# A change to a kernel

A Trainium2 kernel in raw Bass. Each change is traced through the code before it is run; then its result is given, and at the end why.

## The inputs

From the reference program:

~~~python
D_MODEL = 1024
BATCH = 1
SEQ = 256
DEPTH = 4
CHUNK = 64
N_MIXERS = 3
N_A = (DEPTH + 2) // 3
N_B = (DEPTH + 1) // 3
N_C = DEPTH // 3
D_FF = 2816
EPS = 1e-6
NEG_INF = -1e30
HEADS_A = 16
HEAD_DIM_A = D_MODEL // HEADS_A
LEFT_CHUNKS = 8
BAND = (LEFT_CHUNKS + 1) * CHUNK
REL_CLIP = 128
GMLP_CHUNK = 128
D_GATE = D_MODEL
GMLP_GROUPS = 8
GMLP_GROUP_DIM = D_GATE // GMLP_GROUPS
HEADS_C = 8
HEAD_DIM_C = D_MODEL // (2 * HEADS_C)
Q_BLOCK = 128
DEPTH_2 = 2
MEM_LEN = 256
NEG_INF_2 = -1e30
FORCE_SCORE = 1e4
CONV_CH = 512
CONV_WIDTH = 31
NSA_HEADS = 8
NSA_KV_GROUPS = 2
NSA_HEAD_DIM = 64
CMP_BLOCK = 32
CMP_STRIDE = 16
CMP_HIDDEN = 256
SLC_BLOCK = 64
N_SELECT = 16
WINDOW = 512
NSA_QBLOCK = 64
MLA_HEADS = 4
Q_RANK = 384
KV_RANK = 256
QK_NOPE = 128
QK_ROPE = 64
V_DIM = 128
ROPE_THETA = 10000.0
ATTN_QBLOCK = 128
REL_BUCKETS = 32
REL_MAX_DIST = 128
XATTN_HEADS = 4
XATTN_HEAD_DIM = 128
FFN_HIDDEN = -(-8 * D_MODEL // (3 * 256)) * 256
_drawn_inputs = setup_inputs
def setup_inputs(seed=0):
    out = dict(first_inputs(seed))
    for name, value in second_inputs(seed + 1).items():
        if name != "x":
            out[name + "_2"] = value
    return out
def setup_inputs(seed=0):
    import zlib
    import numpy as np
    out = dict(_drawn_inputs(seed))
    spreads = {}
    factors = {'b_ln_g': 3.661,
     'b_ln_b': 3.528,
     'rel_bias_2': 8.0,
     'norm_mix_2': 8.0,
     'norm_xattn_2': 8.0,
     'norm_mem_2': 8.0,
     'norm_ffn_2': 6.562,
     'norm_final_2': 2.704,
     'conv_b_2': 7.538,
     'conv_ln_g_2': 8.0,
     'conv_ln_b_2': 8.0,
     'cmp_pos_k_2': 8.0,
     'cmp_w1_k_2': 4.474,
     'cmp_b1_k_2': 8.0,
     'cmp_w2_k_2': 4.443,
     'cmp_b1_v_2': 8.0,
     'mla_norm_q_2': 8.0,
     'mla_norm_kv_2': 8.0}
    for name, (base, spread) in spreads.items():
        noise = np.random.default_rng([zlib.crc32(name.encode()), seed]).standard_normal(out[name].shape)
        drawn = base * np.exp(spread * noise) if base else spread * noise
        out[name] = jnp.asarray(drawn.astype(out[name].dtype))
    for name, factor in factors.items():
        out[name] = (out[name] * factor).astype(out[name].dtype)
    return out
~~~

## The kernel

This version passes the check below. Parts that the changes do not touch are left out, as marked.

~~~python
import math
from contextlib import ExitStack
import concourse.bass as bass
from concourse import mybir
F32 = mybir.dt.float32
F32R = mybir.dt.float32r
I32 = mybir.dt.int32
ALU = mybir.AluOpType
ACT = mybir.ActivationFunctionType
AX = mybir.AxisListType
P = 128
S = 256
# ... lines 13 to 33 left out
CMP_BLOCK = 32
CMP_STRIDE = 16
CMP_HIDDEN = 256
N_CMP = (S - CMP_BLOCK) // CMP_STRIDE + 1
# ... lines 38 to 56 left out
class Signal:
    def __init__(self, sem, reached, step=1):
        self.sem, self.reached, self.step, self.count = sem, reached, step, 0
    def next(self, key):
        self.count += self.step
        self.reached[key] = self.count
        return self.step
    def also(self, key):
        self.reached[key] = self.count
    def at(self, key):
        return self.reached.get(key, 1)
# ... lines 68 to 87 left out
        while bank in [self.which[(self.n + k) % len(self.which)] for k in range(n)]:
# ... lines 89 to 101 left out
def weight_chunks(w):
    out = []
    def cols(key, m, c0, n, each=256):
        for h, c in enumerate(range(c0, c0 + n, each)):
# ... lines 106 to 108 left out
    def rows(key, m, nk):
        n, total = m.shape[1], m.shape[0] // P
        for h, k0 in enumerate(range(0, total, nk)):
# ... lines 112 to 119 left out
        at = 0
# ... lines 121 to 124 left out
    def ffn(key, w_in, w_out):
        halves((key, "first"), w_in, (0, 256), (D_FF, 256))
        for g in range(1, GROUPS_F):
            for kind, c0 in (("gate", 0), ("up", D_FF)):
                halves((key, kind, g), w_in, (c0 + 256 + (g - 1) * 512, 512))
        rows((key, "out"), w_out, 2)
    for i in range(DEPTH):
        ffn(("ff1", i), w["ff1_w_in"][i], w["ff1_w_out"][i])
        kind, j = i % 3, i // 3
        win, wo = [("a_w_qkv", "a_w_o"), ("b_w_in", "b_w_o"), ("c_w_qkv", "c_w_o")][kind]
        for c in (2, 3, 0, 1) if kind == 1 else (4, 5, 0, 1, 2, 3):
            if kind == 1 or c >= 4:
                halves((("mix", i), "in", c), w[win][j], (c * 512, 512))
            else:
                cols((("mix", i), "in", c), w[win][j], c * 512, 512)
# ... lines 140 to 142 left out
    for l in range(DEPTH2):
        w_in = w["w_in_2"][l]
        L = ("l2", l)
# ... lines 146 to 148 left out
        for c in range(2):
            cols((*L, "glu", c), w_in, c * 512, 512)
# ... lines 151 to 170 left out
        cols((*L, "xk"), w["w_xkv_2"][l], 0, 512)
        halves((*L, "xv"), w["w_xkv_2"][l], (512, 512))
        cols((*L, "xq"), w["w_xq_2"][l], 0, 512)
# ... lines 174 to 181 left out
def build(nc, w, out, plan, stop=None):
    chunks = weight_chunks(w)
    chunk_index = {key: n for n, (key, _) in enumerate(chunks)}
# ... lines 185 to 188 left out
    for n, one in enumerate(whole):
# ... lines 190 to 193 left out
        high_in.append(None if one else turn_of % RING)
        high_after.append(None if one else ring_user.get(turn_of % RING))
        if not one:
            ring_user[turn_of % RING] = n
            turn_of += 1
    with ExitStack() as ctx:
        def sb(name, shape, dt=F32):
            return ctx.enter_context(nc.sbuf_tensor("sb_" + name, shape, dt))
        def signal(name, step=1):
# ... lines 203 to 207 left out
        lam = sb("lam", [P, 8])
# ... lines 209 to 226 left out
        tmp = sb("tmp", [P, 512])
        sc = sb("sc", [P, 3, 2 * S])
        prT = sb("prT", [P, 2, 2 * S])
        sums = sb("sums", [P, NT, 32])
        inv = sb("inv", [P, NT, 32])
# ... lines 232 to 316 left out
        hid_sums = tmp[:, :].rearrange("p (v n) -> p v n", v=2)
# ... lines 318 to 330 left out
        dve_read = signal("dve_read")
# ... lines 332 to 338 left out
        scored = signal("scored")
        maxed = signal("maxed")
        weighed = signal("weighed")
# ... lines 342 to 348 left out
        readers = (act_read, dve_read, maxed)
# ... lines 350 to 358 left out
        tile, row = 0, 0
# ... lines 360 to 395 left out
        gain_n = {key: n for n, (key, _) in enumerate(row_gains)}
# ... lines 397 to 403 left out
        for l in range(DEPTH2):
            stages += [("l2", l), ("xattn", l), ("ff3", l)]
# ... lines 406 to 416 left out
        def gain_before(st):
            kind, i = st
            return {"ff1": ("g", i, 0), "mix": ("g", i, 2), "ff2": ("g", i, 4), "l2": ("norm_mix_2", i),
                    "xattn": ("norm_xattn_2", i), "ff3": ("norm_ffn_2", i)}[kind]
# ... lines 421 to 426 left out
        def output(st, t, h):
            key = ((st, "y", h), t) if st[0] in ("mix", "l2") else ((st, "y"), t, h)
            return (SB, TB)[t].of(key), key
        def stage_of(key):
            if key[0] == "l2":
                return ("xattn", key[1]) if key[2] in ("xq", "xk", "xv", "xo") else ("l2", key[1])
# ... lines 433 to 436 left out
        def halves(n, cols=slice(0, SLOT)):
            return Split(ring_parts[:, high_in[n], cols], ring_parts[:, raw_in[n], cols])
# ... lines 439 to 445 left out
        last_chunk = max(n for n, (key, _) in enumerate(chunks) if stage_of(key) in stages)
# ... lines 447 to 449 left out
        def _(sp):
# ... lines 451 to 469 left out
            for n, (key, parts) in enumerate(chunks):
# ... lines 471 to 489 left out
        def settle(eng, ins, sig, key=None):
            ins.then_inc(sig.sem, sig.next(key if key is not None else ("n", sig.count)))
            eng.wait_ge(sig.sem, sig.count)
        def rev(table, t, kn):
            top = P * (t + 1)
            return table[..., top:top - kn:-1]
        def units_of(st):
            kind, i = st
            units = []
            if kind == "mix":
                for t in range(NT):
                    kn = P * (t + 1)
                    n = 1024 // kn
                    for s in (s0 + m + half for s0 in range(0, 16, n) for half in range(2) for m in range(0, n, 2)):
# ... lines 504 to 507 left out
                        if i % 3 == 2 and t == 0:
                            acc, c0 = (st, "map", s // 8, s % 2), (s % 8) // 2 * width
                        units.append(dict(
                            qk=[(qT[rows, s // 2, t * P:(t + 1) * P], kT[rows, s // 2, 0:kn])],
                            t=t, kn=kn, v=[v_rows[:, b, v0:v0 + width] for b in range(t + 1)],
                            acc=acc, c0=c0, width=width, col=s, head=s))
            elif kind == "l2":
                for t in range(NT):
                    for br in range(3):
                        for h in (range(NSA_HEADS) if t == 0 or br == 0 else (0, 1, 4, 5, 2, 3, 6, 7)):
# ... lines 518 to 520 left out
                            if br == 0:
                                kn = min(N_CMP, (P * (t + 1) - CMP_BLOCK) // CMP_STRIDE + 1)
                                k = kcT[rows, g * N_CMP:g * N_CMP + kn]
                                v = [vc[0:kn, g, :]]
                            else:
                                kn = P * (t + 1)
                                k = (kslcT if br == 1 else kwinT)[rows, 0:kn]
                                v = [vslc[:, b, g * DH:g * DH + DH] if br == 1 else
                                     vwin[:, b, g * DH:g * DH + DH] for b in range(t + 1)]
                            units.append(dict(qk=[(q, k)], t=t, kn=kn, v=v, br=br,
                                              acc=(st, "o", t, br), c0=h * DH, width=DH, col=br * 8 + h, head=h))
            elif kind == "mla":
                for t in range(NT):
                    for h in range(MLA_HEADS):
                        kn = P * (t + 1)
                        tok = slice(t * P, (t + 1) * P)
                        units.append(dict(
                            qk=[(qnT[:, h, tok], knT[:, h, 0:kn]), (qpz[:, h, tok], kpT[:, 0:kn])],
                            t=t, kn=kn, v=[vm[:, b, h * P:(h + 1) * P] for b in range(t + 1)],
                            acc=(st, "o", t, 0), c0=h * P, width=P, col=24 + h, head=h))
            elif kind == "xattn":
                for t in range(NT):
                    for h in range(X_HEADS):
                        units.append(dict(
                            qk=[(xqT[:, h, t * P:(t + 1) * P], xkT[:, h, :])], t=t, kn=S,
                            v=[xv[:, b, h * P:(h + 1) * P] for b in range(NT)],
                            acc=(st, "o", t, 0), c0=h * P, width=P, col=24 + h, head=h))
            for n, u in enumerate(units):
                u["first"] = n == 0 or not any(m["acc"] == u["acc"] for m in units[:n])
                u["last"] = not any(m["acc"] == u["acc"] for m in units[n + 1:])
                u["blocks"] = [(b * P, min(P, u["kn"] - b * P)) for b in range(len(u["v"]))]
            return units
        def groups_of(st):
            kind, i = st
            groups, units = [], units_of(st)
            following = groups_of(("mla", i)) if kind == "l2" else []
            while units:
                u = units[0]
                n = 4 if u["kn"] <= P else 2
                mine, units = units[:n], units[n:]
                h, kn = u["head"], u["kn"]
                if kind == "mix" and i % 3 == 0:
                    bias, scale = [rev(relA[:, h:h + 2 * n - 1:2, :], u["t"], kn)], DH ** -0.5
                elif kind == "mix":
                    scale = DH ** -0.5
                    bias = [rev(relC[:, m["head"] // 2:m["head"] // 2 + 1, :], u["t"], kn) for m in mine]
                elif kind == "l2" and u["br"] == 0:
                    top = P * (u["t"] + 1) - (CMP_BLOCK - 1)
                    bias, scale = [relN[:, h:h + n, top:top - CMP_STRIDE * (kn - 1) - 1:-CMP_STRIDE]], DH ** -0.5
                elif kind == "l2":
                    bias, scale = [rev(relN[:, h:h + n, :], u["t"], kn)], DH ** -0.5
                else:
                    line, scale = ((rev(causal, u["t"], kn), (NOPE + ROPE) ** -0.5) if kind == "mla" else (zeros, P ** -0.5))
                    bias = [line.unsqueeze(1).broadcast_to([P, n, kn])]
# ... lines 575 to 582 stand in the diff
            def arrived(key):
                n = chunk_index[key]
                if whole[n]:
                    pe.wait_ge(slot_loaded[n % LOADS].sem, slot_loaded[n % LOADS].at(key))
                else:
                    pe.wait_ge(low_ready.sem, low_ready.at(n))
            def mm(o, lhsT, rhs, start, stop):
                return nc.tensor.matmul(o, lhsT, rhs, start=start, stop=stop)
            def split_mm(o, lhsT, rhs, start, stop):
                for n, (a, b) in enumerate(three(lhsT, rhs)):
                    ins = mm(o, a, b, start and n == 0, stop and n == 2)
                return ins
            def pair_mm(o, src, weights, b, first, last, high, low, between=None):
                act_sig, act_key = high
                dve_sig, dve_key = low
                pair = (2 * b, 2 * b + 1)
                pe.wait_ge(act_sig.sem, act_sig.at(act_key))
                for k in pair:
                    mm(o, src(k).high, weights(k).high, first and k == pair[0], False)
                    mm(o, src(k).high, weights(k).low, False, False)
                if between:
                    between()
                pe.wait_ge(dve_sig.sem, dve_sig.at(dve_key))
                for k in pair:
                    ins = mm(o, src(k).low, weights(k).high, False, last and k == pair[1])
                return ins
            awaited = []
            def product(key, pairs, width, rows=P, c0=0, bank=None, done=True, between=None):
                o = (G.take(pe, key) if bank is None else bank)[0:rows, c0:c0 + width]
                for n, (lhsT, rhs) in enumerate(pairs):
# ... lines 613 to 616 left out
                    one = split_mm if type(lhsT) is Split else mm
                    ins = one(o, lhsT, rhs, n == 0, n == len(pairs) - 1)
                if done:
                    ins.then_inc(matmul_done.sem, matmul_done.next(key))
            def to_columns(key, one, nk, ready=None, nt=NT, take=G):
                banks = []
                for t in range(nt):
                    if ready:
                        pe.wait_ge(rows_ready.sem, rows_ready.at(ready(t)))
                    for b in range((nk + 1) // 2):
                        if t == 0:
                            banks.append(take.take(pe, (key, b)))
                        for kt in range(2 * b, min(2 * b + 2, nk)):
                            ins = one(banks[b][:, (kt % 2) * S + t * P:(kt % 2) * S + (t + 1) * P], t, kt)
                        if t == nt - 1:
                            ins.then_inc(transposed.sem, transposed.next((key, b)))
            def turned(src):
# ... lines 634 to 662 left out
            def first_rows(st, ckeys, key):
                n = (st, "norm")
                early = in_rows(st) and st != stages[0]
                for t in range(NT):
# ... lines 667 to 670 left out
                    for h, ckey in enumerate(ckeys):
# ... lines 672 to 692 left out
            def rows_gemm(ckeys, key, src, banks=None, before=None):
                if banks is None:
                    banks = [G.take(pe, (key, t)) for t in range(NT)]
                for h, ckey in enumerate(ckeys):
# ... lines 697 to 712 left out
            def merged_output(st, ckeys, between):
                banks = []
                for t in range(NT):
                    turned_tile((st, "mT"), t, merged, (OUTER, FOUR)[t])
                    banks.append([(SB, TB)[t].take(pe, ((st, "y", c), t)) for c in range(2)])
                    for h, ckey in enumerate(ckeys[:2]):
# ... lines 719 to 734 left out
            def branch_gemm(st, name, n, src, take, between=None, n_high=None):
                L, key = ("l2", st[1]), (st, "y" + name)
# ... lines 737 to 755 left out
            def tiled_output(st, turn_rest, take):
                ckeys = [(st, "out", c, h) for c in range(2) for h in range(2)]
                banks = []
                for t in range(NT):
# ... lines 760 to 764 left out
                    for h, ckey in enumerate(ckeys[:2]):
# ... lines 766 to 780 left out
            def wide_gemm(st, ckeys, key, src, between=None, second=None):
# ... lines 782 to 795 left out
                for n in range(together):
                    if between and n == 4:
                        between()
                    if second and n == 1:
                        second()
# ... lines 801 to 819 left out
            def ffn(st):
                first_rows(st, [(st, "first", h) for h in range(2)], lambda t: (st, "up", 0, t))
                for g in range(1, GROUPS_F):
                    for kind in ("gate", "up"):
                        banks = [G.take(pe, (st, kind, g, t)) for t in range(NT)]
                        for h in range(2):
                            ckey = (st, kind, g, h)
                            arrived(ckey)
                            s = view(ckey)
                            for t in range(NT):
# ... lines 830 to 832 left out
                                if h == 1:
                                    ins.then_inc(matmul_done.sem, matmul_done.next((st, kind, g, t)))
                            if h == 0:
                                ins.then_inc(matmul_done.sem, matmul_done.next((st, kind, g, "half")))
                            chunk_end[ckey] = (st, kind, g, 1 if h else "half")
                            if kind == "gate" and h == 0:
                                turned_hidden(st, g - 1, YB)
                wide_gemm(st[0], [(st, "out", m) for m in range(KF // 2)], (st, "y"), hidT, set_up if st == stages[0] else None,
                          lambda: turned_hidden(st, GROUPS_F - 1, G))
            def turned_hidden(st, g, banks):
                for t in range(NT):
                    pe.wait_ge(dve_read.sem, dve_read.at((st, "up", g, t)))
                for b in range(2 if g else 1):
                    bank = banks.take(pe, (st, "hid", g, b))
                    for c in range(2):
                        for t in range(NT):
                            ins = nc.tensor.transpose(bank[:, c * S + t * P:c * S + (t + 1) * P],
                                                      hid_f[:, t, (2 * b + c) * P:(2 * b + c + 1) * P], ident[:, :])
                    ins.then_inc(transposed.sem, transposed.next((st, "hid", g, b)))
            def attention(st, latent_inputs=None, tail=None, lead=None, lead_at=2):
                groups = groups_of(st)
                banks = {}
                for i in range(len(groups) + 3):
                    if lead and i == lead_at:
                        lead()
                    if i < len(groups):
                        g = groups[i]
                        if latent_inputs and g["of"] == "mla" and groups[i - 1]["of"] != "mla":
                            latent_inputs()
                        if g["place"] == 0:
                            pair = [SCORES.take(pe, (st, "s", i + m)) for m in range(2)]
                            for j in range(g["n"]):
# ... lines 865 to 885 stand in the diff
                        ins.then_inc(transposed.sem, transposed.next((st, "p", i - 2)))
                    if i >= 3:
                        g = groups[i - 3]
                        for acc in g["begins"]:
                            banks[acc] = SUMMED.take(pe, acc)
                        turned_by = act_read if g["copier"] == "act" else dve_read
                        pe.wait_ge(turned_by.sem, turned_by.at((st, "p", i - 3)))
                        for j, u in enumerate(g["units"]):
                            for b, (k0, n) in enumerate(u["blocks"]):
                                c = (j * g["blocks"] + b) * P
                                ins = mm(banks[u["acc"]][:, u["c0"]:u["c0"] + u["width"]], prT[0:n, (i - 3) % 2, c:c + P],
                                         u["v"][b], b == 0, b == len(u["blocks"]) - 1)
                        ins.then_inc(matmul_done.sem, matmul_done.next((st, "pv", i - 3)))
            def output_columns(st, nk):
                to_columns((st, "oT"), turned(lambda t, kt: o_rows[:, t, kt * P:(kt + 1) * P]), nk, lambda t: (st, "o", t))
                awaited.extend(((st, "oT"), b) for b in range(nk // 2))
            def mixer(st):
                i = st[1]
                if i % 3 == 1:
                    first_rows(st, [(st, "in", 2, h) for h in range(2)], lambda t: ((st, "in", 2), t))
                    for c in (3, 0, 1):
                        if c == 1:
                            pe.wait_ge(pool_step.sem, pool_step.at("spatial"))
                            to_columns((st, "ws"), turned(lambda t, kt: ws[:, kt, :]), GROUPS_B, nt=1, take=YB)
                        rows_gemm([(st, "in", c, h) for h in range(2)], (st, "in", c), hT)
# ... lines 911 to 936 left out
            def branches(st):
                l = st[1]
                L = ("l2", l)
                first_rows(st, [(*L, "rest", h) for h in range(2)], lambda t: ((st, "rest", 0), t))
                rows_gemm([(*L, "rest", "last", h) for h in range(2)], (st, "rest", 1), hT)
                def keys_and_tokens(ckey, names):
                    arrived(ckey)
                    s = view(ckey)
                    for h, name in enumerate(names):
# ... lines 946 to 952 left out
                for c in range(6):
                    banks = None
                    if c in (1, 2):
                        v = c - 1
                        pe.wait_ge(dve_read.sem, dve_read.at((st, "blk", v)))
                        hid_bank = YB.take(pe, (st, "hid sums", v))
                        banks = [G.take(pe, ((st, "merge", c), t)) for t in range(NT)]
                    def compress(h):
# ... lines 961 to 966 left out
                        key = (st, "hid sums", v) if h else (st, "hid half", v)
# ... lines 968 to 970 left out
                    if banks:
                        hid_bank = YB.take(pe, (st, "hid", v))
                        pe.wait_ge(dve_step.sem, dve_step.at("fold"))
                        pe.wait_ge(act_read.sem, act_read.at((st, "hid sums", v)))
# ... lines 975 to 986 left out
                    if c == 4:
                        to_columns((st, "latT"), turned(lambda t, kt: rest[:, t, R_CQ + kt * P:R_CQ + (kt + 1) * P]), 5,
# ... lines 989 to 1007 left out
                to_columns((st, "convT"), turned(lambda t, kt: xn[:, t, kt * P:(kt + 1) * P]), CT, lambda t: (st, "conv", t))
                arrived((*L, "ukv", 0))
                s = view((*L, "ukv", 0))
                for h in range(MLA_HEADS):
                    product((st, "kn", h), [(s[:, k, h * 256:h * 256 + P], oT[:, 3 + k, :]) for k in range(2)], S)
# ... lines 1013 to 1017 left out
                to_columns((st, "peT"), turned(lambda t, kt: rope_rows[:, t, kt * P:(kt + 1) * P]), 3, lambda t: (st, "rope"), take=TB)
                pe.wait_ge(dve_read.sem, dve_read.at((st, "vc", 1)))
                pe.wait_ge(act_read.sem, act_read.at((st, "kwin")))
                def latent_inputs():
# ... lines 1022 to 1025 left out
                    pe.wait_ge(act_read.sem, act_read.at((st, "kn", 3)))
                    pe.wait_ge(pool_step.sem, pool_step.at(("qpz", l)))
                def sparse_columns():
                    to_columns((st, "oT"), turned(lambda t, kt: o_rows[:, t, kt * P:(kt + 1) * P]), 4, lambda t: (st, "o", t), take=MIDDLE)
                def latent_columns():
                    to_columns((("mla", l), "oT"), turned(lambda t, kt: mla_rows[:, t, kt * P:(kt + 1) * P]), 4,
# ... lines 1032 to 1041 left out
            def memory(st):
                L = ("l2", st[1])
# ... lines 1044 to 1092 left out
            for st in stages:
                {"ff1": ffn, "ff2": ffn, "ff3": ffn, "mix": mixer, "l2": branches, "xattn": memory}[st[0]](st)
        @block.scalar
        def _(act):
# ... lines 1097 to 1167 left out
            def ffn(st):
                norm_high(st, 1)
                for t in range(NT):
                    ahead((st, "first", t))
# ... lines 1172 to 1203 left out
                    squares_free()
                    c = (2 * b + m) * P
                    ins = nc.scalar.activation(xn[:, 0, 512:640], o_rows[:, t, c:c + P], ACT.Square,
                                               accum_out=ssum[:, 2 * b + m:2 * b + m + 1])
                    ins.then_inc(squared.sem, squared.next((st, "subln", t, b)))
            def attention(st, lead=None):
                groups = groups_of(st)
                differential = st[0] == "mix" and st[1] % 3 == 2
                for i in range(len(groups) + 2):
                    if lead and i == 2:
                        lead()
                    if differential and i >= 5:
                        for _, name, *which in groups[i - 5]["ends"]:
                            if name == "o":
                                head_squares(st, *which)
                            elif which[1]:
                                for b in (2 * which[0], 2 * which[0] + 1):
                                    head_squares(st, 0, b)
                    if i >= 2 and groups[i - 2]["copier"] == "act":
                        g = groups[i - 2]
                        act.wait_ge(transposed.sem, transposed.at((st, "p", i - 2)))
                        if i >= 4:
                            act.wait_ge(matmul_done.sem, matmul_done.at((st, "pv", i - 4)))
                        copy(prT[0:g["rows"], i % 2, 0:g["width"]], TB.of((st, "p", i - 2))[0:g["rows"], 0:g["width"]]) \
# ... lines 1228 to 1239 stand in the diff
                    stage_before_ended(st)
                    act.wait_ge(lines_stored.sem, lines_stored.at("l"))
                    act.dma_start(relA, bass.AP(tensor=line_dram[i // 3].tensor, offset=0,
                                                ap=[[1, P], [3 * P, HEADS_A], [1, TW]])) \
                        .then_inc(table_loaded.sem, table_loaded.next(st))
                if i % 3 == 1:
                    stage_before_ended(st)
                    act.dma_start(ws, w["b_w_s"][0].rearrange("g t s -> t g s")) \
                        .then_inc(spatial_loaded.sem, spatial_loaded.next("ws"))
                norm_high(st, 1)
                if i % 3 == 1:
                    def spatial_columns():
                        for b in (0, 2):
                            act.wait_ge(transposed.sem, transposed.at(((st, "ws"), b)))
                            for kt in (2 * b, 2 * b + 1):
                                ins = copy(wsT[:, kt, :], G.of(((st, "ws"), b))[:, (kt % 2) * S:(kt % 2) * S + P])
                            ins.then_inc(act_read.sem, act_read.next(((st, "ws"), b)))
                    for c in (2, 3, 0, 1):
                        if c == 1:
                            spatial_columns()
                        for t in range(NT):
                            ahead((st, "in", c, t))
                            act.wait_ge(matmul_done.sem, matmul_done.at(((st, "in", c), t)))
                            if c == 2:
# ... lines 1264 to 1295 left out
            def branches(st):
                l = st[1]
                L = ("l2", l)
# ... lines 1299 to 1324 left out
                for t in range(NT):
                    act.wait_ge(dve_read.sem, dve_read.at(((st, "rest", 1), t)))
                    for n, (c0, c1) in enumerate(((R_CQ, R_CKV), (R_CKV, R_KPE))):
# ... lines 1328 to 1349 left out
                for c in range(6):
                    for key in gate_keys(L, c):
                        ahead(key)
                    if c in (1, 2):
                        v = c - 1
                        act.wait_ge(matmul_done.sem, matmul_done.at((st, "hid sums", v)))
                        copy(hid_sums[:, v, :], G.of((st, "hid sums", v))[:, 0:CMP_HIDDEN]) \
                            .then_inc(act_read.sem, act_read.next((st, "hid sums", v)))
# ... lines 1358 to 1369 left out
                nc.scalar.activation(lam[:, 7:8], lam[:, 6:7], ACT.Silu).then_inc(act_step.sem, act_step.next((st, "silu")))
# ... lines 1371 to 1386 left out
                for h in range(MLA_HEADS):
                    act.wait_ge(matmul_done.sem, matmul_done.at((st, "kn", h)))
                    copy(knT[:, h, :], G.of((st, "kn", h))[:, 0:S]).then_inc(act_read.sem, act_read.next((st, "kn", h)))
# ... lines 1390 to 1422 left out
            def memory(st):
                l = st[1]
                L = ("l2", l)
# ... lines 1426 to 1448 left out
            def set_up():
                gains_in(2)
                act.wait_ge(dve_step.sem, dve_step.at("lambda"))
                nc.scalar.activation(lam[:, 2:4], lam[:, 0:2], ACT.Exp).then_inc(act_step.sem, act_step.next("lambda"))
# ... lines 1453 to 1472 left out
            for st in stages:
                {"ff1": ffn, "ff2": ffn, "ff3": ffn, "mix": mixer, "l2": branches, "xattn": memory}[st[0]](st)
        @block.gpsimd
        def _(pool):
            def step(ins, key=None):
                settle(pool, ins, pool_step, key)
# ... lines 1479 to 1498 left out
            for st in stages:
                follows = norm_after(st)
                plain = bool(follows) and follows != "final" and in_rows(follows[0])
                kind, i = st
                if kind == "mix" and i % 3 == 1:
# ... lines 1504 to 1507 left out
                if kind == "mix" and i % 3 == 2:
# ... lines 1509 to 1517 left out
                if kind == "l2":
# ... lines 1519 to 1533 left out
                if kind == "xattn":
# ... lines 1535 to 1544 left out
        def _(dve):
            V = nc.vector
            def step(ins, key=None):
                settle(dve, ins, dve_step, key)
# ... lines 1549 to 1581 left out
            def turn(st, between=None):
# ... lines 1583 to 1586 left out
                for t in range(NT):
# ... lines 1588 to 1606 left out
                    for h in range(2):
# ... lines 1608 to 1613 left out
                        else:
                            dve.wait_ge(matmul_done.sem, matmul_done.at(key))
                            settle(dve, V.tensor_tensor(x[:, t, half], x[:, t, half], bank[:, :], ALU.add), dve_read, key)
# ... lines 1617 to 1661 left out
            def ffn(st):
                norm_low(st, 1)
                row_mean(st, 1)
                for t in range(NT):
                    ahead((st, "first", t))
# ... lines 1667 to 1678 left out
                        dve.wait_ge(act_read.sem, act_read.at((st, "gate", g, t)))
                        dve.wait_ge(matmul_done.sem, matmul_done.at((st, "up", g, t)))
                        V.scalar_tensor_tensor(hid_f[:, t, :], G.of((st, "up", g, t))[:, :], row_factor_of(st, t), silu[:, t, :],
                                               ALU.mult, ALU.mult) \
                            .then_inc(dve_read.sem, dve_read.next((st, "up", g, t)))
                    if st == stages[0] and g in (1, 2):
                        (set_up_lines if g == 1 else set_up_angles)()
                for m in range(KF // 2 - 1):
                    ahead((st, "out", m))
                    if m == 0:
                        hidden_low(st, GROUPS_F - 1)
                    if m == 4 and st == stages[0]:
                        set_up_rest()
                turn(st)
            def hidden_low(st, g):
                for b in range(2 if g else 1):
                    dve.wait_ge(act_step.sem, act_step.at((st, "hid", g, b)))
                    k = 2 * (2 * g - 1 + b) if g else 0
                    V.tensor_tensor(hidT.low[:, k:k + 2, :], G.of((st, "hid", g, b))[:, :].rearrange("p (c s) -> p c s", c=2),
                                    hidT.high[:, k:k + 2, :].bitcast(F32), ALU.subtract) \
                        .then_inc(dve_read.sem, dve_read.next((st, "hid", g, b)))
            def attention(st, evacuate, tail=None, lead=None):
                groups = groups_of(st)
                for i in range(len(groups) + 4):
                    if lead and i == 2:
# ... lines 1704 to 1718 stand in the diff
                        if i >= 4:
                            dve.wait_ge(matmul_done.sem, matmul_done.at((st, "pv", i - 4)))
                        V.tensor_copy(prT[0:g["rows"], i % 2, 0:g["width"]], TB.of((st, "p", i - 2))[0:g["rows"], 0:g["width"]]) \
                            .then_inc(dve_read.sem, dve_read.next((st, "p", i - 2)))
                    if i >= 4 and groups[i - 4]["ends"]:
                        dve.wait_ge(matmul_done.sem, matmul_done.at((st, "pv", i - 4)))
                        for acc in groups[i - 4]["ends"]:
                            evacuate(acc, G.of(acc))
                    if tail and i == len(groups) + 2:
                        tail()
            def heads(bank, n):
                return bank[:, :].rearrange("p (h d) -> p h d", h=n)
            def spread(a, width):
                return a.unsqueeze(2).broadcast_to([a.shape[0], a.shape[1], width])
            def even(st, n, c0, rows=o_rows):
                def f(acc, bank):
                    _, _, t, b = acc
                    cols = slice(c0 + b * n, c0 + (b + 1) * n)
                    step(V.reciprocal(inv[:, t, cols], sums[:, t, cols]))
                    o = rows[:, t, b * 512:(b + 1) * 512].rearrange("p (h d) -> p h d", h=n)
                    settle(dve, V.tensor_tensor(o, heads(bank, n), spread(inv[:, t, cols], 512 // n), ALU.mult), dve_read, acc)
                    if b == (1 if st[0] == "mix" else 0):
                        tick(rows_ready, ((st, "oT"), t) if st[0] in ("mix", "xattn") else (st, "o", t))
                return f
            def differential(st):
                factor = 1.0 - (0.8 - 0.6 * math.exp(-0.3 * st[1]))
                open_heads = []
                def mean_of_heads(t, b):
                    dve.wait_ge(squared.sem, squared.at((st, "subln", t, b)))
                    V.tensor_scalar(mean_sq[:, 8 * t + 2 * b:8 * t + 2 * b + 2], ssum[:, 2 * b:2 * b + 2], 1.0 / (P * factor ** 2),
                                    EPS / factor ** 2, ALU.mult, ALU.add) \
                        .then_inc(mean_ready.sem, mean_ready.next((st, "subln", t, b)))
                def normed(t, b):
                    dve.wait_ge(rstd_ready.sem, rstd_ready.at((st, "subln", t, b)))
                    for h in (2 * b, 2 * b + 1):
                        o = o_rows[:, t, h * P:(h + 1) * P]
                        ins = V.scalar_tensor_tensor(o, o, rstd[:, 8 * t + h:8 * t + h + 1], subln[:, :], ALU.mult, ALU.mult)
                    if b == 3:
                        ins.then_inc(rows_ready.sem, rows_ready.next(((st, "oT"), t)))
                def f(acc, bank):
                    _, name, t, b = acc
                    older = list(open_heads)
                    if name == "o":
                        both = bank[:, :].rearrange("p (h m d) -> p h m d", h=2, m=2)
# ... lines 1763 to 1793 stand in the diff
                    _, _, t, br = acc
                    cols = inv[:, t, 8 * br:8 * br + 8]
                    step(V.reciprocal(cols, sums[:, t, 8 * br:8 * br + 8]))
                    if t == 0 and br == 0:
                        step(V.tensor_scalar(cols, cols, valid[:, 0:1], None, ALU.mult))
                    if br == 0:
                        dve.wait_ge(act_step.sem, act_step.at((st, "gates")))
                    step(V.tensor_tensor(cols, cols, rest[:, t, R_GATE + br:R_GATE + 24:3], ALU.mult))
                    o = o_rows[:, t, 0:512]
                    oh = o.rearrange("p (h d) -> p h d", h=8)
                    th = tmp[:, :].rearrange("p (h d) -> p h d", h=8)
                    settle(dve, V.tensor_tensor(oh if br == 0 else th, heads(bank, 8), spread(cols, DH), ALU.mult), dve_read, acc)
                    if br:
                        ins = V.tensor_tensor(o, o, tmp[:, :], ALU.add)
                        if br == 2:
                            settle(dve, ins, rows_ready, (st, "o", t))
                        else:
                            step(ins)
                return f
            def distances(c):
                if c == 1:
                    dve.wait_ge(pool_step.sem, pool_step.at("distances"))
                    step(V.scalar_tensor_tensor(relC, relC, -1.0, relC, ALU.mult, ALU.max))
                else:
                    for h in range(4 * (c - 2), 4 * (c - 1)):
                        step(V.tensor_scalar(relC[:, h, :], relC[:, h, :], -(DH ** 0.5) * 2.0 ** (-8.0 * (h + 1) / HEADS_C), None, ALU.mult))
            def mixer(st):
                i = st[1]
                norm_low(st, 1)
                if i % 3 == 1:
# ... lines 1824 to 1843 left out
                    for t in range(NT):
# ... lines 1845 to 1847 left out
                        settle(dve, ins, dve_read, ("gain", "ln_g") if t == 1 else ("ln", t))
                        ins = V.tensor_tensor(g, g, gain_row[gain_n["ln_b"] % 2][:, :], ALU.add)
                        settle(dve, ins, rows_ready, (st, "v", t))
# ... lines 1851 to 1855 left out
                    for t in range(NT):
                        for h in range(2):
# ... lines 1858 to 1864 left out
                            settle(dve, ins, dve_read, (st, "sv", t, h))
# ... lines 1866 to 1895 left out
            def merge(st, name, n, t, halves=range(2)):
# ... lines 1897 to 1899 left out
                for h in halves:
# ... lines 1901 to 1904 left out
                    ins = V.tensor_tensor(m if n == 0 else tmp[:, :], bank[:, :], gate, ALU.mult)
                    settle(dve, ins, dve_read, (k, t, h))
                    if n:
                        ins = V.tensor_tensor(m, m, tmp[:, :], ALU.add)
                        if n == 2 and h == 1:
                            settle(dve, ins, rows_ready, ((st, "mT"), t))
                        else:
                            step(ins)
            def branches(st):
                l = st[1]
                norm_low(st, 1)
                L = ("l2", l)
                for n, (c0, c1) in enumerate(((0, 512), (512, N_REST))):
# ... lines 1918 to 1935 left out
                for n, (c0, c1) in enumerate(((R_CQ, R_CKV), (R_CKV, R_KPE))):
# ... lines 1937 to 1945 left out
                for n, (c0, c1) in enumerate(((R_CQ, R_CKV), (R_CKV, R_KPE))):
# ... lines 1947 to 2010 left out
                for t in range(NT):
                    ins = V.tensor_scalar(xn[:, t, 0:CONV_CH], TB.of((st, "conv_rows", t))[:, :], moments[:, t, 0:1],
                                          rstd[:, 4 + t:5 + t], ALU.subtract, ALU.mult)
                    settle(dve, ins, dve_read, (st, "conv_rows", t))
                    tick(rows_ready, (st, "conv", t))
                def rotate(x1, x2, cos, sin, shape, outs, key):
                    r = [tmp[:, n * P:n * P + shape * 32].rearrange("p (h d) -> p h d", h=shape) for n in range(4)]
# ... lines 2018 to 2021 left out
                    settle(dve, ins, dve_read, key)
# ... lines 2023 to 2077 left out
            def memory(st):
                l = st[1]
                L = ("l2", l)
# ... lines 2081 to 2116 left out
            def set_up_angles():
                for n in range(2):
                    step(V.tensor_tensor(tmp[:, 0:DH], lam_in[:, 2 * n, :], lam_in[:, 2 * n + 1, :], ALU.mult))
                    step(V.tensor_reduce(lam[:, n:n + 1], tmp[:, 0:DH], AX.X, ALU.add), "lambda")
# ... lines 2121 to 2124 left out
                turns = tmp[:, 0:64].rearrange("p (t f) -> p t f", t=NT)
# ... lines 2126 to 2133 left out
            def set_up_rest():
                for n in (1, 3):
# ... lines 2136 to 2141 left out
                    settle(dve, ins, dve_read, ("gains", n))
                step(V.tensor_reduce(fold[:, :, :], ident[:, :].rearrange("p (n g c) -> p g c n", n=4, g=2), AX.X, ALU.add), "fold")
                dve.wait_ge(matmul_done.sem, matmul_done.at("line"))
                settle(dve, V.tensor_scalar(lines[0:NSA_HEADS, 2, :], G.of("line")[0:NSA_HEADS, 0:3 * P], DH ** 0.5, None, ALU.mult),
# ... lines 2146 to 2150 left out
                step(V.tensor_tensor(lam[:, 5:6], lam[:, 3:4], lam[:, 2:3], ALU.subtract))
                step(V.tensor_scalar(lam[:, 6:7], lam[:, 5:6], lambda_init, None, ALU.subtract))
# ... lines 2153 to 2155 left out
            for st in stages:
                {"ff1": ffn, "ff2": ffn, "ff3": ffn, "mix": mixer, "l2": branches, "xattn": memory}[st[0]](st)
# ... lines 2158 to 2163 left out
def kernel(**inputs):
# ... lines 2165 to 2168 left out
    for _ in range(3):
        nc = bacc.Bacc("TRN2", target_bir_lowering=False, num_devices=1)
        arrays, args = {}, {}
        for name in _INS:
            a = np.ascontiguousarray(inputs[name])
            arrays[f"in_{name}_dram"] = a
            args[name] = nc.dram_tensor(f"in_{name}_dram", a.shape, mybir.dt.from_np(a.dtype), kind="ExternalInput").ap()
        out = nc.dram_tensor("out_0_dram", (1, S, D), F32, kind="ExternalOutput").ap()
        build(nc, args, out, plan, STOP)
    return run_bass_kernel_spmd(nc, [arrays], core_ids=[0]).results[0]["out_0_dram"]
~~~

## The check

Each version is built for the chip and then run in the instruction-level simulator with its race detector on. The run must end, and the outputs must be finite and agree with the reference within bounds. A version can fail by a data race, a semaphore race, a deadlock, NaN or inf, wrong values, a read of memory that it has not written, or a refusal by the build. The simulator fills memory that was never written with NaN and refuses most reads of bytes that still belong to an earlier tile.

## Change 1, to the kernel above

~~~diff
--- before.py
+++ after.py
@@ -575,8 +575,10 @@
                 groups.append(dict(units=mine, n=n, t=u["t"], kn=kn, bias=bias, scale=scale,
                                    rows=u["blocks"][0][1], blocks=len(u["blocks"]), width=P * n * len(u["blocks"]),
                                    begins=[m["acc"] for m in mine if m["first"]], ends=[m["acc"] for m in mine if m["last"]],
-                                   copier="act" if kn == S and True else "dve",
+                                   copier="act" if kn == S or kind == "l2" and u["br"] == 0 else "dve",
                                    of=kind, place=len(groups) % 2 if kind in ("mix", "l2") else None))
+            for i, g in enumerate(groups):
+                g["apart"] = i < 2
             return groups + following
         @block.tensor
         def _(pe):
@@ -865,21 +867,25 @@
                                 for m in range(2):
                                     (q, k), = groups[i + m]["units"][j]["qk"]
                                     ins = mm(pair[m][:, j * g["kn"]:(j + 1) * g["kn"]], q, k, True, True)
-                                    if j == g["n"] - 1:
-                                        ins.then_inc(scored.sem, scored.next((st, i + m)))
+                                    if groups[i + m]["apart"] or j == g["n"] - 1:
+                                        ins.then_inc(scored.sem, scored.next((st, i + m, j)))
                         elif g["place"] is None:
                             bank = SCORES.take(pe, (st, "s", i))
                             for j, u in enumerate(g["units"]):
                                 for n, (q, k) in enumerate(u["qk"]):
                                     ins = mm(bank[:, j * g["kn"]:(j + 1) * g["kn"]], q, k, n == 0, n == len(u["qk"]) - 1)
-                            ins.then_inc(scored.sem, scored.next((st, i)))
+                                if g["apart"] or j == g["n"] - 1:
+                                    ins.then_inc(scored.sem, scored.next((st, i, j)))
                     if tail and i == len(groups) + 1:
                         tail()
                     if 2 <= i <= len(groups) + 1:
                         g = groups[i - 2]
-                        pe.wait_ge(weighed.sem, weighed.at((st, i - 2)))
+                        if not g["apart"]:
+                            pe.wait_ge(weighed.sem, weighed.at((st, i - 2, g["n"] - 1)))
                         bank = TB.take(pe, (st, "p", i - 2))
                         for j, u in enumerate(g["units"]):
+                            if g["apart"]:
+                                pe.wait_ge(weighed.sem, weighed.at((st, i - 2, j)))
                             for b, (k0, n) in enumerate(u["blocks"]):
                                 c, k0 = (j * g["blocks"] + b) * P, j * g["kn"] + k0
                                 ins = nc.tensor.transpose(bank[0:n, c:c + P], sc[:, (i - 2) % 3, k0:k0 + n], ident[:, :])
@@ -1228,12 +1234,16 @@
                             .then_inc(act_read.sem, act_read.next((st, "p", i - 2)))
                     if i < len(groups):
                         g = groups[i]
-                        act.wait_ge(maxed.sem, maxed.at((st, "s", i)))
+                        if not g["apart"]:
+                            act.wait_ge(maxed.sem, maxed.at((st, "s", i)))
                         for j, u in enumerate(g["units"]):
+                            if g["apart"]:
+                                act.wait_ge(maxed.sem, maxed.at((st, "m", i, j)))
                             part_of = sc[:, i % 3, j * g["kn"]:(j + 1) * g["kn"]]
                             ins = nc.scalar.activation(part_of, part_of, ACT.Exp, scale=-1.0, bias=nmax[:, i % 3, j:j + 1],
                                                        accum_out=sums[:, u["t"], u["col"]:u["col"] + 1])
-                        ins.then_inc(weighed.sem, weighed.next((st, i)))
+                            if g["apart"] or j == g["n"] - 1:
+                                ins.then_inc(weighed.sem, weighed.next((st, i, j)))
             def mixer(st):
                 i = st[1]
                 if i % 3 == 0:
@@ -1704,15 +1714,20 @@
                         lead()
                     if i < len(groups):
                         g = groups[i]
-                        dve.wait_ge(scored.sem, scored.at((st, i)))
+                        if not g["apart"]:
+                            dve.wait_ge(scored.sem, scored.at((st, i, g["n"] - 1)))
                         if i >= 3:
                             dve.wait_ge(transposed.sem, transposed.at((st, "p", i - 3)))
                         bank, each = SB.of((st, "s", i)), g["bias"][0].shape[1]
                         for j in range(g["n"]):
                             cols = slice(j * g["kn"], (j + 1) * g["kn"])
+                            if g["apart"]:
+                                dve.wait_ge(scored.sem, scored.at((st, i, j)))
                             ins = V.tensor_tensor_reduce(sc[:, i % 3, cols], bank[:, cols], g["bias"][j // each][:, j % each, :],
                                                          -g["scale"], BIG, ALU.add, ALU.min, nmax[:, i % 3, j:j + 1])
-                        ins.then_inc(maxed.sem, maxed.next((st, "s", i)))
+                            if g["apart"] or j == g["n"] - 1:
+                                ins.then_inc(maxed.sem, maxed.next((st, "m", i, j)))
+                        maxed.also((st, "s", i))
                     if 2 <= i <= len(groups) + 1 and groups[i - 2]["copier"] == "dve":
                         g = groups[i - 2]
                         dve.wait_ge(transposed.sem, transposed.at((st, "p", i - 2)))
@@ -1763,31 +1778,30 @@
                         turned = [(t, b, both[:, :, 0, :], both[:, :, 1, :])]
                     else:
                         first, second = (heads(G.of((st, "map", t, m)), 4) for m in range(2))
-                        turned = [(0, 2 * t + n, first[:, 2 * n:2 * n + 2, :], second[:, 2 * n:2 * n + 2, :]) for n in range(2)] if b else []
+                        turned = [(0, 2 * t + n, first, second) for n in range(2)] if b else []
                     if turned:
                         for one in older:
                             mean_of_heads(*one)
-                        for one in turned:
-                            combine(*one)
+                        combine(turned[0][0], turned[0][1], 2 * len(turned), *turned[0][2:4])
                         if name == "map":
-                            for m in range(2):
-                                dve_read.also((st, "map", t, m))
+                            dve_read.also((st, "map", t, 1))
+                            dve_read.also((st, "o", 0, 2 * t))
                         for one in older:
                             normed(*one)
                         open_heads[:] = [one[0:2] for one in turned]
                     if acc == (st, "o", NT - 1, 3):
                         mean_of_heads(NT - 1, 3)
                         normed(NT - 1, 3)
-                def combine(t, b, first, second):
-                    cols = inv[:, t, 4 * b:4 * b + 4]
-                    step(V.reciprocal(cols, sums[:, t, 4 * b:4 * b + 4]))
-                    step(V.tensor_scalar(cols[:, 1:4:2], cols[:, 1:4:2], lam[:, 6:7], None, ALU.mult))
-                    t0 = tmp[:, 0:256].rearrange("p (h d) -> p h d", h=2)
-                    step(V.tensor_tensor(t0, first, spread(cols[:, 0:4:2], P), ALU.mult))
-                    for h in range(2):
+                def combine(t, b, n, first, second):
+                    cols = inv[:, t, 4 * b:4 * b + 2 * n]
+                    step(V.reciprocal(cols, sums[:, t, 4 * b:4 * b + 2 * n]))
+                    step(V.tensor_scalar(cols[:, 1:2 * n:2], cols[:, 1:2 * n:2], lam[:, 6:7], None, ALU.mult))
+                    t0 = tmp[:, 0:n * P].rearrange("p (h d) -> p h d", h=n)
+                    settle(dve, V.tensor_tensor(t0, first, spread(cols[:, 0:2 * n:2], P), ALU.mult), dve_read, (st, "map", b // 2, 0))
+                    for h in range(n):
                         ins = V.scalar_tensor_tensor(o_rows[:, t, (2 * b + h) * P:(2 * b + h + 1) * P], second[:, h, :],
                                                      cols[:, 2 * h + 1:2 * h + 2], t0[:, h, :], ALU.mult, ALU.add)
-                    ins.then_inc(dve_read.sem, dve_read.next((st, "o", t, b)))
+                    ins.then_inc(dve_read.sem, dve_read.next((st, "o", t, b + n // 2 - 1)))
                 return f
             def sparse(st):
                 def f(acc, bank):
~~~

### Trace

**Step 1. The hunks in order.**
- `groups_of`: `copier` becomes "act" for `kn == S` and for the l2 groups with `br == 0`. Each list's first two groups get `apart`, set before `following` is appended. Touches prT, TB and act_read/dve_read keys.
- PE attention: `scored` keys gain `j`, with one increment per unit in apart groups. The `weighed` wait becomes per unit there. Touches SCORES and TB banks.
- ACT attention: per-unit waits on `(st, "m", i, j)`, per-unit `weighed` increments.
- DVE attention: per-unit `scored` waits and `maxed` increments, and an `also` for `(st, "s", i)`.
- `differential`: both pairs of a map bank are combined in one call with n = 4. tmp use grows from 256 to 512 columns, and `dve_read` gets a key `(st, "map", b // 2, 0)` after the first multiply.

**Step 2. Copier for br 0.** t = 0 gives kn = min(15, 96//16+1 = 7) = 7, and t = 1 gives 15. n = 4, blocks = 1, width = 512, rows = 7 or 15. ACT copies `prT[0:7, i % 2, 0:512]` from TB, which ScalarE may read. It waits for `transposed` p(i-2) and, from i = 4, for `matmul_done` pv(i-4), the last reader of that prT slot. PE chooses `act_read if g["copier"] == "act"`. The DVE branch tests the same field, so exactly one engine copies. For "mla", `kind == "l2"` is false, so `u["br"]` is never looked up.

**Step 3. Does the new ACT copy form a cycle?** At ACT trip 2 it needs p(0). PE reaches that after `weighed` of group 0, which ACT issued at trip 0. At trip 8 it needs p(6) and pv(4). PE trip 7 issues pv(4) after copy p(4), done at DVE trip 6. The need always points to an earlier trip, so no cycle comes from here.

**Step 4. Score keys.** For i = 0 the pair loop covers groups 0 and 1, both apart. With n = 4 it increments in the order (0,0), (1,0), (0,1), (1,1), to eight. DVE waits for `(st, 0, 0)` = base+1, `(st, 0, 1)` = base+3, and so on. MATMULs complete in program order, so the counts name the right products. At i = 2 only j = n-1 increments, and DVE asks for `(st, i, g["n"] - 1)`. In mla, place is None and the first two following groups are apart under combined indices. All keys match.

**Step 5. Do exponentials and transposes match?** ACT awaits `(st, "m", i, j)` before reading `nmax[:, i % 3, j:j + 1]` and its sc columns. PE awaits `(st, i - 2, j)` before that unit's transposes. Non-apart groups use `(st, "s", i)`, which `also` sets to the last count, and `(st, i - 2, n - 1)`. DVE's sc reuse at i >= 3 still waits for transposes of i-3. The names agree on writer and reader.

**Step 6. Score bank shared in time.** After `scored` (st, 0, 0), DVE reads columns 0 to kn of a bank while PE may write columns kn to 2·kn of the same bank. The bytes are disjoint. The Trainium skill's PSUM page says that a TensorE write and a VectorE access to one bank × quadrant in the same cycle collide, even at disjoint columns. Only the one-unit wait stands between them. This exposure is real on the chip; whether the simulator's detector works at bank or byte grain is not shown. It stays as a possible race.

**Step 7. Shapes in `combine`.** Stage ("mix", 2), t = 0: a map bank viewed by `heads(..., 4)` is [P, 4, 128]. The list has two entries, so n = 4 and b = 2t. cols = `inv[:, 0, 8t:8t + 8]`, the union of the former two slices. t0 = `tmp[:, 0:512]`, exactly tmp's width. Output heads are 4t to 4t+3, inside o_rows. For "o", n = 2 and the numbers are the old ones. The multiply has one PSUM input (`first`) and SBUF scalars; the later op has `second` in PSUM and t0 in SBUF. Legal. The multiply is settled before t0 is read.

**Step 8. Completion keys of the outputs.** For a map the last increment is named `(st, "o", 0, 2t + 1)`, and `also` gives 2t the same count. For "o", b + 1 - 1 = b. `mean_of_heads` and `normed` still receive both entries.

**Step 9. The new key, run through all calls.** The multiply's line ends with `dve_read, (st, "map", b // 2, 0)`, unconditionally. Map calls: b = 0 names map (0,0), b = 2 names map (1,0). The t = 1 calls have b = 0, 1, 2, 3 and name `(st, "map", 0, 0)` twice, then `(st, "map", 1, 0)` twice. `Signal.next` does `self.reached[key] = self.count`, so the last call wins. The final value of map (0,0) is the count reached in the combine of `(st, "o", 1, 1)`; that of map (1,0) is reached in `(st, "o", 1, 3)`.

**Step 10. Does PE see the last value?** PE is traced before DVE in one build, so its DVE counts come from an earlier one. `kernel` builds three times with the same `plan`, and `at` reads `reached`. Hence the last build sees the overwritten values. Formerly both map keys were set once by `also`.

**Step 11. Who waits on map (0,0)?** `readers = (act_read, dve_read, maxed)`, and a bank is taken through `SUMMED.take(pe, acc)`. The body of take is left out; the keyed reader design means that it waits for the previous user's read. Accumulators come as map 00, 01, 10, 11, then o 10, 11, 12, 13. PSUM has eight banks, and the SB and TB pools hold two apiece at least, since `merged_output` keeps two outputs in each. So at most four remain for the sums if the pools are disjoint, as their uses suggest. With four, o 10 follows map 00; with three, map 11 does.

**Step 12. Follow that wait.** With four, PE stops before the first pv matmul of o 10 until `dve_read` reaches the combine of o 11. DVE calls that combine only after `matmul_done` for the pv of o 11, which PE issues later in its own stream. PE waits for DVE and DVE for PE. Even five banks would place the wait at o 11 itself. With four, the map (1,0) bank makes the same cycle at o 12.

**Step 13. Weighing.** The reused key gives a certain cycle in ("mix", 2) once `take` waits on the recorded read. The score-bank overlap would come earlier, in ("mix", 0), but depends on bank-grain detection. The remaining hunks close. The forecast is a hang in the differential mixer, with the bank conflict as the rival.

Verdict before the run: it deadlocks (chance of passing: 13 in 100).

### Result

The version failed with a data race.

~~~text
PsumBankConflict: PSUM bank conflict (core 0): DVE READ(bank4) and the earlier PE WRITE(bank4) both use PSUM bank 4, partitions 0-31, and nothing orders them: the earlier instruction is PE instruction #1361 and engine DVE is only synchronized with PE instructions through #1355.
Prior Instruction I-2665 :  PE Matmult out=[dt.float32@bank4_set+384:[[512, 128], [1, 128]]] in=[dt.float32@sb_arena_set+4864:[[13988, 64], [1, 128]], dt.float32@sb_arena_set+768:[[13988, 64], [1, 128]]] start_tensor_calc=True stop_tensor_calc=True tile_size=(64, 128) tile_position=(0, 0)  update:S[scored]++1
Current Instruction I-23105 : DVE TENSOR_TENSOR_REDUCE_ADD_MIN wait:S[scored]>=1 out=[dt.float32@sb_sc_set:[[1536, 128], [1, 128]], dt.float32@sb_nmax_set:[[12, 128], [1, 1]]] in=[dt.float32@bank4_set:[[512, 128], [1, 128]], dt.float32@sb_arena_set+8320:[[13988, 128], [-1, 128]], 300000000000000000000000000000000000000, -0.125] isa_opcode=174 verify=True op_name=TENSOR_TENSOR_REDUCE_ADD_MIN rd1_en=True subdim=0 shape=CustomDveShape.TTSS imm2=0.0 row=1 perf_max=0 stateful=False 
~~~

## Trying a fix

Step 6 found this: DVE I-23105 waits `scored` >= 1 and reads bank 4, columns 0-127, while PE #1361 writes column 384, the fourth unit. #1355 is the first of seven interleaved matmuls. The patch also mends the reused map key of steps 9 to 12.

~~~diff
--- before.py
+++ after.py
@@ -868,5 +868,5 @@
                                     (q, k), = groups[i + m]["units"][j]["qk"]
                                     ins = mm(pair[m][:, j * g["kn"]:(j + 1) * g["kn"]], q, k, True, True)
-                                    if groups[i + m]["apart"] or j == g["n"] - 1:
+                                    if j == g["n"] - 1:
                                         ins.then_inc(scored.sem, scored.next((st, i + m, j)))
                         elif g["place"] is None:
@@ -875,5 +875,5 @@
                                 for n, (q, k) in enumerate(u["qk"]):
                                     ins = mm(bank[:, j * g["kn"]:(j + 1) * g["kn"]], q, k, n == 0, n == len(u["qk"]) - 1)
-                                if g["apart"] or j == g["n"] - 1:
+                                if j == g["n"] - 1:
                                     ins.then_inc(scored.sem, scored.next((st, i, j)))
                     if tail and i == len(groups) + 1:
@@ -1715,6 +1715,5 @@
                     if i < len(groups):
                         g = groups[i]
-                        if not g["apart"]:
-                            dve.wait_ge(scored.sem, scored.at((st, i, g["n"] - 1)))
+                        dve.wait_ge(scored.sem, scored.at((st, i, g["n"] - 1)))
                         if i >= 3:
                             dve.wait_ge(transposed.sem, transposed.at((st, "p", i - 3)))
@@ -1722,6 +1721,4 @@
                         for j in range(g["n"]):
                             cols = slice(j * g["kn"], (j + 1) * g["kn"])
-                            if g["apart"]:
-                                dve.wait_ge(scored.sem, scored.at((st, i, j)))
                             ins = V.tensor_tensor_reduce(sc[:, i % 3, cols], bank[:, cols], g["bias"][j // each][:, j % each, :],
                                                          -g["scale"], BIG, ALU.add, ALU.min, nmax[:, i % 3, j:j + 1])
@@ -1798,5 +1795,6 @@
                     step(V.tensor_scalar(cols[:, 1:2 * n:2], cols[:, 1:2 * n:2], lam[:, 6:7], None, ALU.mult))
                     t0 = tmp[:, 0:n * P].rearrange("p (h d) -> p h d", h=n)
-                    settle(dve, V.tensor_tensor(t0, first, spread(cols[:, 0:2 * n:2], P), ALU.mult), dve_read, (st, "map", b // 2, 0))
+                    settle(dve, V.tensor_tensor(t0, first, spread(cols[:, 0:2 * n:2], P), ALU.mult), dve_read,
+                           (st, "map", b // 2, 0) if n == 4 else None)
                     for h in range(n):
                         ins = V.scalar_tensor_tensor(o_rows[:, t, (2 * b + h) * P:(2 * b + h + 1) * P], second[:, h, :],
~~~

Every score bank is read only after its last matmul, in pair and single groups alike. The per-unit `maxed` and `weighed` handoffs stay, since they pass SBUF data. Each map key is now set once, by the combine that reads its bank, so the expected cycle in ("mix", 2) goes. The extra `dve_read` counts stay consistent because all waits use recorded values. Left-out lines that still ask for an old `weighed` or `scored` key are the main risk. Chance of passing: 85 in 100.

The patched version passed the check.

The run confirms that one `scored` increment and one wait per group clear the conflict, though not on a chip. The pair loop issues eight interleaved matmuls for these two groups; the seven named above are only those from #1355 through #1361. The patch cures the fault and gives up DVE's start before PE finishes the bank; per-unit `maxed` and `weighed` handoffs stay. The `None` key for n = 2 removes a real overwrite, but no run tested it alone, and "the expected cycle" rests on the left-out `take`.

## Why change 1 failed

The deciding rule is in the Trainium skill's PSUM page: access by two engines is ordered by bank × quadrant, not by address. Before the change, one increment after the group's last matmul and DVE's wait on `scored.at((st, i))` protected the whole bank. A chip is exposed too: where the accesses overlap in time, the page gives `PSUM_COLLISION` and mostly wrong data for the reader. Not run on a chip.

The trace in hindsight. Step 6 found the right pair of accesses, but left open whether the detector works at bank grain. Step 13 then ranked the hang above it, although no wait orders unit 0's read with units 1 to 3, and this stands in ("mix", 0), ahead of ("mix", 2). Step 4 holds for the keys: the counts name the right products, which does not show that PE has finished with the bank.

Steps 9 to 12 describe a second fault. The overwritten key `(st, "map", b // 2, 0)` is real in the code, and the patched version no longer sets it from the n = 2 calls. Its pass therefore does not show whether the key would have hung, and the first run stopped at the bank conflict. The hang leans on the body of `take` and on bank counts that are left out, so "certain" in step 13 holds only under the condition stated there.

To carry over. When a wait on a PSUM bank is split from per group to per slice, check whether the producer still writes other columns of that bank and quadrant after the increment. Disjoint columns do not separate the accesses of two engines to one bank and quadrant.
